# A change to a kernel

A Trainium2 kernel in Tile for eight cores. Each change is traced through the code before it is run; then its result is given, and at the end why.

## The inputs

From the reference program:

~~~python
D_MODEL = 2048
BATCH = 1
SEQ = 1024
DEPTH = 1
CTX_LEN = 256
GRID_W = 64
D_MIX = D_MODEL
D_RWKV = D_MIX // 2
D_POOL = D_MIX - D_RWKV
HEAD_DIM = 64
N_HEADS = D_RWKV // HEAD_DIM
N_DIR = 2
LORA_W = 64
LORA_A = 64
POOL_WINDOWS = (2, 4, 8, 16)
N_POOL_GROUPS = len(POOL_WINDOWS)
POOL_GROUP = D_POOL // N_POOL_GROUPS
N_SHIFT = 3 * D_RWKV + N_DIR * (LORA_W + LORA_A)
O_G_RWKV = N_SHIFT
O_POOL = O_G_RWKV + D_RWKV
O_G_POOL = O_POOL + D_POOL
D_IN = O_G_POOL + D_POOL
RMS_EPS = 1e-6
LNX_EPS = 64e-5
kernel_name = "hybrid_rwkv7_pool_parallel_heads"
_first_inputs = setup_float32
_narrow_inputs = setup_float32
~~~

The reference program's inputs, by name, type and shape, before any split over the cores:

~~~text
x: bfloat16 [1, 1024, 2048]
c: bfloat16 [1, 2048]
ctx: bfloat16 [1, 256, 2048]
c_ctx: bfloat16 [2048]
norm_g: bfloat16 [1, 2048]
w_ada: bfloat16 [1, 2048, 6144]
b_ada: bfloat16 [1, 6144]
w_in: bfloat16 [1, 2048, 6400]
shift_mu: bfloat16 [1, 2, 3328]
w0: bfloat16 [1, 2, 1024]
w_up: bfloat16 [1, 2, 64, 1024]
a0: bfloat16 [1, 2, 1024]
a_up: bfloat16 [1, 2, 64, 1024]
k_k: bfloat16 [1, 1024]
k_a: bfloat16 [1, 1024]
r_k: bfloat16 [1, 16, 64]
lnx_g: bfloat16 [1, 1024]
lnx_b: bfloat16 [1, 1024]
w_pool: bfloat16 [1, 4, 256, 256]
pool_scale: bfloat16 [1, 1024]
w_out: bfloat16 [1, 2048, 2048]
final_g: bfloat16 [2048]
~~~

## The kernel

This version passes the check below. Parts that the changes do not touch are left out, as marked.

~~~python
import numpy as np
import ml_dtypes
from concourse import bass, mybir
BF = mybir.dt.bfloat16
F32 = mybir.dt.float32
ACTF = mybir.ActivationFunctionType
ALU = mybir.AluOpType
NB = ml_dtypes.bfloat16
KAP = float(np.exp(-0.5))
GROUPS = [list(range(8))]
O_LORA = 3072
O_G = 3328
O_P = 4352
O_GP = 5376
def input_shard_spec():
    ax = ("core_a", "core_b", "hbm")
    return {
# ... lines 18 to 28 left out
        "pool_scale": (None, ax),
        "w_pool": (None, ("core_a", "core_b"), None, "hbm"),
    }
def _consts():
    eye = np.eye(128, dtype=np.float32)
    i64 = np.concatenate([np.eye(64), np.eye(64)], 0).astype(np.float32)
# ... lines 35 to 41 left out
    for d in (0, 1):
        st = up_s if d == 0 else up_s.T
        inc = up_i if d == 0 else up_i.T
        blocks[d] = [inc, inc, st * b16, st.T * b16, st.T * (1 - b16), st.T]
# ... lines 46 to 49 left out
    cst = np.concatenate([eye, i64, bd, cm, mask, ones2], 1)
    pools = []
    for w in (2, 4, 8, 16):
# ... lines 53 to 58 left out
        pools.append(np.kron(np.eye(2), m))
    return cst.astype(NB), np.stack(pools).astype(NB).reshape(4 * 128, 128)
C_EYE, C_I64, C_BD, C_CM, C_MASK, C_ON2, C_END = 0, 128, 192, 320, 448, 832, 834
def kernel(tc, ins, outs):
# ... lines 63 to 65 left out
    cst_d = nc.inline_tensor(cst_np, name="cst_tab")
    pm_d = nc.inline_tensor(pool_np, name="pool_tab")
    pid = nc.partition_id()
    from contextlib import ExitStack
    es = ExitStack()
    with es:
        big = es.enter_context(tc.sbuf_pool(name="big", bufs=1))
# ... lines 73 to 78 stand in the diff
        def psum(shape, tag, dt=F32):
            if tag == "fl" and not phase2:
                rotp.append(rotp.pop(0))
                tag = rotp[-1]
            if tag in ("fl", "st"):
                return ps.tile([128, 512], F32, name="ps_" + tag, tag=tag, bufs=1)
            if tag == "pj":
# ... lines 86 to 91 stand in the diff
                    inst.ins, dep.ins.name, mybir.DependencyInfo(mybir.DependencyClass.Sync, mybir.DependencyReason.DATA), reason="order"
                )
        KB = 1024
        XT = [big.tile([128, 8, 8, 160], BF, name=f"XT{i}", offset=20 * KB * i) for i in range(2)]
        WOFF = {6: 40, 7: 44, 1: 48, 2: 52, 0: 56, 3: 60, 4: 64, 5: 68}
        W = {b: big.tile([128, 16, 128], BF, name=f"W{b}", offset=o * KB) for b, o in WOFF.items() if o < 56}
        def wtile(b):
            W[b] = big.tile([128, 16, 128], BF, name=f"W{b}", offset=WOFF[b] * KB)
        WADA = big.tile([128, 16, 2, 256], BF, name="WADA", offset=72 * KB)
        Z_SCP, Z_DW, Z_PT, Z_AR, Z_WT, Z_RAW = 72 * KB, 87 * KB, 92 * KB, 98 * KB + 512, 118 * KB + 512, 128 * KB + 512
        xo = big.tile([128, 2048], BF, name="xo", offset=Z_AR)
        xc = big.tile([128, 2048], BF, name="xc", offset=Z_AR + 4 * KB)
        xn = big.tile([128, 2048], BF, name="xn", offset=Z_AR + 8 * KB)
        XO = [big.tile([128, 8, 160], BF, name=f"XO{i}", offset=Z_AR + 12 * KB + 2560 * i) for i in range(2)]
        junk = big.tile([128, 2048], BF, name="junk", offset=Z_WT)
        LG = big.tile([128, 8, 2, 160], BF, name="LG", offset=Z_WT + 4 * KB)
        nc.sync.dma_start(out=xo[:], in_=ins["x"][0, :, :])
        nc.sync.dma_start(out=xc[0:32, :], in_=ins["ctx"][0, :, :])
        cst = sb.tile([128, C_END], BF, name="cst")
        nc.scalar.dma_start(out=cst[:], in_=cst_d[:, :])
        eye = cst[:, C_EYE : C_EYE + 128]
        i64 = cst[:, C_I64 : C_I64 + 64]
# ... lines 114 to 118 left out
        def vecs(lst, eng, nm):
            vr = sb.tile([64, 128], BF, name="vr" + nm)
            n = 0
            for name, src, rows, dst in lst:
                o = vr[n : n + rows, :]
                eng.dma_start(out=o if dst is None else dst(o), in_=src)
                row[name] = (nm, n)
# ... lines 126 to 129 left out
        vr1, n1 = vecs(
            [
                ("c", r128(ins["c"][0, :]), 16, None),
                ("cc", r128(ins["c_ctx"][:]), 16, None),
                ("ng", r128(ins["norm_g"][0, :]), 16, None),
# ... lines 135 to 138 left out
        bada = sb.tile([2, 3, 256], BF, name="bada")
        nc.scalar.dma_start(
            out=bada[:],
            in_=ins["b_ada"][:, :].rearrange("o (j c) -> o j c", j=3)[:, :, bass.ds(pid * 256, 256)].to_broadcast([2, 3, 256]),
        )
        VT = {}
        def vtrans(vr, n, nm):
            vps = psum([128, 64], "pj", BF)
            nc.tensor.transpose(vps[:, 0:n], vr[0:n, :], eye[0:n, 0:n])
            V = sb.tile([128, 64], F32, name="V" + nm)
            nc.vector.tensor_copy(V[:, 0:n], vps[:, 0:n])
            VT[nm] = V
        def col(name, j=0, n=1):
            nm, b = row[name]
            return VT[nm][:, b + j : b + j + n]
        def wada(j, dst):
            return nc.sync.dma_start(
                out=dst, in_=ins["w_ada"][0, :, bass.ds(pid * 256 + 2048 * j, 256)].rearrange("(k p) c -> p k c", p=128)
            )
        def wload(blk, eng=None):
# ... lines 159 to 188 left out
        ph = sb.tile([128, 16], F32, name="ph")
# ... lines 190 to 192 left out
        for src, P in ((xo, 128), (xc, 32)):
            ss = tp.tile([128, 1], F32, name="ss", tag="ss")
            nc.scalar.activation(junk[0:P, :], src[0:P, :], ACTF.Square, accum_out=ss[0:P, :])
            nc.vector.tensor_scalar(out=ss[0:P, :], in0=ss[0:P, :], scalar1=1.0 / 2048, scalar2=1e-6, op0=ALU.mult, op1=ALU.add)
            rs = tp.tile([128, 1], F32, name="rs", tag="rs")
# ... lines 198 to 200 left out
        for (src, P, dst0), rs in zip(((xo, 128, 0), (xc, 32, 128)), rss):
            nc.vector.tensor_scalar(out=xn[0:P, :], in0=src[0:P, :], scalar1=rs[0:P, :], scalar2=None, op0=ALU.mult)
            for g in range(4):
# ... lines 204 to 207 left out
                eng = nc.vector.tensor_copy if g % 2 == 0 else nc.scalar.copy
                xot.append(eng(XO[g // 2][:, (g % 2) * 4 : (g % 2) * 4 + 4, dst0 : dst0 + P], tps[:]))
        vtrans(vr1, n1, "1")
        cs = sb.tile([128, 16, 2], BF, name="cs")
        for i, nm in enumerate(("c", "cc")):
# ... lines 213 to 218 left out
        onb = sb.tile([1, 128], BF, name="onb")
# ... lines 220 to 231 left out
        MA = big.tile([2, 8, 512], F32, name="MA", offset=56 * KB)
        with tc.collective(replica_groups=GROUPS, shared_outs=[XT[0][:], MA[:], XT[1][:]], sems=3) as cc:
            i0 = cc.remote_dma_broadcast_einops(XT[0][:], XO[0][:], remote_sem=cc.sems[0], repeat="R p k t -> S p R k t")
            i1 = cc.remote_dma_broadcast_einops(MA[:], mo[:], remote_sem=cc.sems[1], repeat="R p f -> S p R f")
            i2 = cc.remote_dma_broadcast_einops(XT[1][:], XO[1][:], remote_sem=cc.sems[2], repeat="R p k t -> S p R k t")
            cc.wait_inc(cc.sems[0], i0, acquire=[XT[0][:]])
            cc.wait_inc(cc.sems[1], i1, acquire=[MA[:]])
            cc.wait_inc(cc.sems[2], i2, acquire=[XT[1][:]])
        MSC = sb.tile([128, 16, 2], F32, name="MSC")
        MSH = sb.tile([128, 16, 2], F32, name="MSH")
# ... lines 242 to 253 left out
        msh = nc.vector.tensor_copy(MSH[:].rearrange("p (r b) i -> p r b i", b=2), mtp[:, :, 0, :, :])
# ... lines 255 to 282 left out
        after(nc.sync.dma_start(out=wpl[:], in_=ins["w_pool"][0, 0, :, :].rearrange("(k p) c -> p k c", p=128)), msh)
        pm = sb.tile([128, 128], BF, name="pm")
        after(nc.sync.dma_start(out=pm[:], in_=pm_d[bass.ds((pid // 2) * 128, 128), :]), msh)
        wup = sb.tile([128, 128], BF, name="wup")
        aup = sb.tile([128, 128], BF, name="aup")
        after(nc.sync.dma_start(out=wup[:], in_=ins["w_up"][0, :, :, :].rearrange("d r c -> (d r) c")), msh)
        after(nc.sync.dma_start(out=aup[:], in_=ins["a_up"][0, :, :, :].rearrange("d r c -> (d r) c")), msh)
# ... lines 290 to 297 left out
        def ts(o, i, s1, s2):
            nc.vector.tensor_scalar(out=o, in0=i, scalar1=s1, scalar2=s2, op0=ALU.mult, op1=ALU.add)
        for d in range(2):
            ts(dnew(f"w0h{d}"), col("w0", d), 0.5, 0.0)
            ts(dnew(f"a0h{d}"), col("a0", d), 0.5, 0.0)
        ts(dnew("kah"), col("k_a"), 0.5, 0.0)
        ts(dnew("ka1"), col("k_a"), -0.5, 1.0)
        ts(dnew("nkk"), col("k_k"), -1.0, 0.0)
        DG = sb.tile([128, 5, 3, 128], BF, name="DG")
        for bi, (nm, j) in enumerate((("r", 0), ("k", 0), ("v", 0), ("l", 0), ("l", 1))):
            m0, m1 = (col("mul", j), col("mul", 2 + j)) if nm == "l" else (col("mu", "rkv".index(nm)), col("mu", 3 + "rkv".index(nm)))
            t = dnew(f"mt{bi}")
            nc.vector.tensor_tensor(out=t, in0=m0, in1=m1, op=ALU.add)
            ts(t, t, -1.0, 1.0)
            for q, s in enumerate((t, m0, m1)):
                nc.vector.tensor_scalar(out=DG[:, bi, q, :], in0=eye, scalar1=s, scalar2=None, op0=ALU.mult)
        BONW = sb.tile([128, 128], BF, name="BONW")
        nc.vector.tensor_scalar(out=BONW[:], in0=bdones, scalar1=col("r_k"), scalar2=None, op0=ALU.mult)
        ON2V = sb.tile([128, 2], BF, name="ON2V")
        nc.vector.tensor_scalar(out=ON2V[:], in0=ones2, scalar1=1.0 / 64, scalar2=None, op0=ALU.mult)
        rowz = sb.tile([128, 1024], BF, name="gsil")
        gpsil = sb.tile([128, 1024], BF, name="gpsil")
        RAW = {}
        def raw(nm, off):
            t = big.tile([128, 1284], BF, name="raw_" + nm, offset=off)
            for c0 in (0, 257, 258, 1283):
                after(nc.gpsimd.memset(t[:, c0 : c0 + 1], 0.0), *pows)
            RAW[nm] = t
# ... lines 326 to 331 left out
        def raw_out(t, g, p):
            if g < 0:
                nc.scalar.copy(t[:, 1:257], p)
            else:
                nc.scalar.copy(t[:, 259 + 512 * g : 259 + 512 * g + 512], p)
        SPAN = {-1: (1, 256, 0), 0: (259, 512, 256), 1: (771, 512, 768)}
        def shift(t, bi, g):
            o, nn, _ = SPAN[g]
            p = psum([128, nn], "pj")
            for q, dlt in enumerate((0, -1, 1)):
                nc.tensor.matmul(p[:], lhsT=DG[:, bi, q, :], rhs=t[:, o + dlt : o + dlt + nn], start=(q == 0), stop=(q == 2))
            return p
        def proj_g(blk, g):
            t = psum([128, 512], "fl")
# ... lines 346 to 351 left out
            done.add((blk, g))
            yield
        def lora_g():
            LO = sb.tile([128, 2, 160], BF, name="LO")
            lps = psum([128, 512], "fl")[:, 0:320].rearrange("p (j t) -> p j t", j=2)
            for j in range(2):
                for k in range(16):
                    nc.tensor.matmul(
                        lps[:, j, :], lhsT=W[6 + j][:, k, :], rhs=XT[k // 8][:, bass.ds(pid, 1), k % 8, :], start=(k == 0), stop=(k == 15)
                    )
                yield
            nc.vector.tensor_copy(LO[:], lps)
            with tc.collective(replica_groups=GROUPS, shared_outs=[LG[:]], sems=1) as cc:
                inc = cc.remote_dma_broadcast_einops(LG[:], LO[:], remote_sem=cc.sems[0], repeat="R p j t -> S p R j t")
                cc.wait_inc(cc.sems[0], inc, acquire=[LG[:]])
# ... lines 367 to 372 stand in the diff
                    tps = psum([128, 512], "pj", BF)
                    for j in range(4):
                        nc.tensor.transpose(tps[:, 128 * j : 128 * j + 128], WPR[:, k + j, c2 * 128 : (c2 + 1) * 128], eye)
                    (nc.scalar.copy if c2 else nc.vector.tensor_copy)(WPT[:, c2, k * 128 : k * 128 + 512], tps[:])
                yield
            for kg in range(4):
                wps = psum([128, 4, 128], "pj")
                for j in range(4):
                    k = kg * 4 + j
# ... lines 382 to 385 left out
                (nc.scalar.copy if kg % 2 else nc.vector.tensor_copy)(W[5][:, kg * 4 : kg * 4 + 4, :], wps[:])
                yield
            done.add("fold")
        done = set()
        WPR = big.tile([128, 16, 256], BF, name="WPR", offset=72 * KB)
        nc.sync.dma_start(
            out=WPR[:], in_=ins["w_in"][0, :, bass.ds((pid // 2) * 256 + O_P, 256)].rearrange("(k p) c -> p k c", p=128)
# ... lines 393 to 398 stand in the diff
            raw(f"l{n_}", Z_PT + 2592 * n_)
        firsts = [(1, -1), (1, 0), (1, 1)]
        fps = [psum([128, 256 if g < 0 else 512], "pj")[:] for _, g in firsts]
        for k in range(16):
            for (blk, g), p in zip(firsts, fps):
                pmm(p, blk, g, k)
        for (blk, g), p in zip(firsts, fps):
            raw_out(RAW["rkv"[blk]], g, p)
        AR = [big.tile([128, 20, 2, 64], BF, name=f"AR{d}", offset=Z_AR + 5 * d * KB) for d in range(2)]
        BK = [big.tile([128, 20, 2, 64], BF, name=f"BK{d}", offset=Z_AR + (10 + 5 * d) * KB) for d in range(2)]
        for d in range(2):
            after(nc.gpsimd.memset(AR[d][:, 0:4, 0, :], 0.0), *pows)
        DEC = sb.tile([128, 20, 2], F32, name="DEC")
        MD = sb.tile([128, 20, 2, 2], F32, name="MD")
        VB = sb.tile([128, 20, 2, 64], BF, name="VB")
        after(nc.gpsimd.memset(VB[:], 0.0), *pows)
        VA = sb.tile([128, 16, 2, 2, 64], BF, name="VA")
        after(nc.gpsimd.memset(VA[:], 0.0), *pows)
        vs = sb.tile([128, 1280], BF, name="vs")
        rkd = sb.tile([128, 1024], BF, name="rkd")
        smask = sb.tile([128, 520], BF, name="smask")
        after(nc.gpsimd.memset(smask[:], 1.0), *pows)
        for cix in range(8):
            nc.gpsimd.memset(smask[:, cix * 65 : cix * 65 + 1], 0.0)
        PT = {}
        ksf = sb.tile([128, 1280], BF, name="ksf")
        kkf = sb.tile([128, 1280], BF, name="kkf")
        def lora_shift():
            yield "lora"
            for j in range(2):
                t = RAW[f"l{j}"]
                nc.gpsimd.tensor_copy(t[:, 1:257].rearrange("p (r t) -> p r t", r=8), LG[:, :, j, 128:160])
                (nc.scalar.copy if j else nc.vector.tensor_copy)(t[:, 259:1283].rearrange("p (r t) -> p r t", r=8), LG[:, :, j, 0:128])
            DT["w"] = big.tile([128, 1280], BF, name="DWT", offset=Z_DW)
            DT["a"] = big.tile([128, 1280], BF, name="DAT", offset=Z_DW + 2560)
            yield
            for g in (-1, 0, 1):
                _, nn, t0 = SPAN[g]
                p = shift(RAW["l0"], 3, g)
                nc.scalar.activation(DT["w"][:, t0 : t0 + nn], p[:], ACTF.Tanh)
# ... lines 439 to 441 left out
            for nm, dt, z in (("cum", F32, 0), ("sgp", F32, 2080), ("ep", BF, 4160), ("em", BF, 5216)):
                PT[nm] = big.tile([128, 520], dt, name=nm, offset=Z_PT + z)
        DT = {}
        def prep_k(g):
            _, nn, t0 = SPAN[g]
            ks, kkn = ksf[:, t0 : t0 + nn], kkf[:, t0 : t0 + nn]
            p = shift(RAW["k"], 1, g)
            nc.scalar.copy(ks, p[:])
            sq = tp.tile([128, 512], BF, name="ksq", tag="ksq", bufs=1)
            nc.scalar.activation(sq[:, 0:nn], p[:], ACTF.Square, scale=col("k_k"))
            kn = tp.tile([128, 512], BF, name="kn", tag="kt", bufs=1)
# ... lines 453 to 455 left out
            np_ = psum([128, 8], "pj")
            for j in range(ntk):
                nc.tensor.matmul(np_[:, 2 * j : 2 * j + 2], lhsT=sq[:, 128 * j : 128 * j + 128], rhs=ones2, start=True, stop=True)
            nf = tp.tile([128, 8], F32, name="nf", tag="nf")
            nc.vector.tensor_scalar(out=nf[:, 0 : 2 * ntk], in0=np_[:, 0 : 2 * ntk], scalar1=1e-24, scalar2=None, op0=ALU.max)
            nr = tp.tile([128, 8], F32, name="nr", tag="nr")
            nc.gpsimd.tensor_tensor(out=nr[:, 0 : 2 * ntk], in0=nf[:, 0 : 2 * ntk], in1=ph[:, 0 : 2 * ntk], op=ALU.pow)
            nrb = tp.tile([128, 8, 64], BF, name="nrb", tag="nrb")
            nc.vector.tensor_copy(nrb[:, 0 : 2 * ntk, :], nr[:, 0 : 2 * ntk].unsqueeze(2).to_broadcast([128, 2 * ntk, 64]))
            yield
            yield
            rp = psum([128, nn], "pj")
# ... lines 468 to 477 left out
        def prep_v(g):
# ... lines 479 to 481 left out
            _, nn, t0 = SPAN[g]
# ... lines 483 to 497 left out
        def prep(g):
# ... lines 499 to 501 left out
            _, nn, t0 = SPAN[g]
# ... lines 503 to 506 left out
            def t2(nm, dt=BF, w=None):
                return tp.tile([128, 512 if w is None else w], dt, name=nm, tag=nm, bufs=1)
# ... lines 509 to 513 left out
            for d in range(2):
# ... lines 515 to 519 left out
                nc.scalar.activation(th[:, 0:nn], zp[:], ACTF.Tanh, scale=0.5, bias=dc(f"w0h{d}"))
                ta = t2("ta")
                nc.scalar.activation(ta[:, 0:nn], ap_[:], ACTF.Tanh, scale=0.5, bias=dc(f"a0h{d}"))
                na = t2("na")
                nc.vector.tensor_scalar(out=na[:, 0:nn], in0=ta[:, 0:nn], scalar1=-0.5, scalar2=-0.5, op0=ALU.mult, op1=ALU.add)
                u = t2("u")
                nc.gpsimd.tensor_scalar(out=u[:, 0:nn], in0=ta[:, 0:nn], scalar1=dc("kah"), scalar2=dc("ka1"), op0=ALU.mult, op1=ALU.add)
                kd = t2(f"kd{d}")
                nc.gpsimd.tensor_tensor(out=kd[:, 0:nn], in0=ks, in1=u[:, 0:nn], op=ALU.mult)
                kds.append(kd)
# ... lines 530 to 538 left out
                nc.vector.tensor_scalar(
# ... lines 540 to 544 left out
                    op1=ALU.add,
                )
                if d == 0:
                    nc.vector.tensor_tensor_scan(
                        out=cm[:, 0:w], data0=smask[:, 0:w], data1=sg[:, 0:w], initial=0.0, op0=ALU.mult, op1=ALU.add
                    )
                else:
                    nc.vector.tensor_tensor_scan(
# ... lines 553 to 557 left out
                        op1=ALU.add,
# ... lines 559 to 561 left out
                nc.scalar.activation(ep[:, 0:w], cm[:, 0:w], ACTF.Exp, scale=-KAP)
                nc.scalar.activation(em[:, 0:w], cm[:, 0:w], ACTF.Exp, scale=KAP)
# ... lines 564 to 572 left out
                nc.scalar.activation(dv, cv[:, :, tot], ACTF.Exp, scale=-KAP)
# ... lines 574 to 577 left out
                cs_ = slice(c0, c0 + nch)
                nc.vector.tensor_tensor(out=AR[d][:, cs_, 1, :], in0=v3(kkn), in1=epv[:, :, eo : eo + 64], op=ALU.mult)
                nc.vector.tensor_tensor(out=BK[d][:, cs_, 0, :], in0=v3(b_[:, 0:nn]), in1=emv[:, :, io : io + 64], op=ALU.mult)
                nc.vector.tensor_tensor(out=BK[d][:, cs_, 1, :], in0=v3(kd[:, 0:nn]), in1=emv[:, :, io : io + 64], op=ALU.mult)
                if g >= 0:
                    nc.vector.tensor_tensor(out=AR[d][:, cs_, 0, :], in0=v3(rs_[:, 0:nn]), in1=epv[:, :, io : io + 64], op=ALU.mult)
            if g >= 0:
                kt = t2("kt")
# ... lines 586 to 594 stand in the diff
            p = psum([128, 4, 128], "pj")
            for j in range(4):
                for d in range(2):
                    t0 = chunk(i0 + j, d) * 64
                    nc.tensor.matmul(p[64 * d : 64 * d + 64, j, :], lhsT=vs[:, t0 : t0 + 64], rhs=cmat, start=True, stop=True)
            for d in range(2):
                ds_ = slice(64 * d, 64 * d + 64)
                (nc.vector.tensor_copy if d else nc.scalar.copy)(VA[ds_, i0 % 16 : i0 % 16 + 4, :, d, :], p[ds_].rearrange("p i (h v) -> p i h v", h=2))
        SCP = WT = SBD = UB = None
        MX = [None, None]
        def setup2():
            nonlocal SCP, WT, SBD, UB
            SCP = big.tile([128, 20, 2, 3, 64], BF, name="SCP", offset=Z_SCP)
            WT = [big.tile([128, 20, 2, 64], BF, name=f"WT{d}", offset=Z_WT + 5 * d * KB) for d in range(2)]
            SBD = big.tile([128, 16, 2, 2, 64], BF, name="SBD", offset=40 * KB)
            UB = big.tile([128, 16, 2, 2, 64], BF, name="UB", offset=48 * KB)
            nc.gpsimd.memset(SBD[:, 0], 0.0)
            nc.gpsimd.memset(UB[:], 0.0)
        WO = {}
        def load_wo(rng):
            woffs = [4 * i for i in range(10)] + [60, 64, 68, 56, 128.5, 132.5]
            for n in rng:
                kk_ = (n + 8) % 16
                WO[kk_] = big.tile([128, 2048], BF, name=f"WO{kk_}", offset=int(woffs[n] * KB))
                nc.sync.dma_start(out=WO[kk_][:], in_=ins["w_out"][0, kk_ * 128 : kk_ * 128 + 128, :])
        def a2a(src, dst):
# ... lines 621 to 627 stand in the diff
            par = (i0 // 2) % 2
            for q in range(2):
                i = i0 + q
                for h in range(2):
                    hs = slice(64 * h, 64 * h + 64)
                    p = psum([128, 7, 64], "sc")
                    for d in range(2):
                        c = chunk(i, d)
                        o = p[64 * d : 64 * d + 64]
                        A_, B_, K_ = AR[d][hs, c, 1, :], BK[d][hs, c, 0, :], BK[d][hs, c, 1, :]
                        I_ = i64[hs, :]
                        mm(o[:, 3, :], lhsT=B_, rhs=A_, start=True, stop=True)
                        mm(o[:, 1, :], lhsT=B_, rhs=I_, start=True, stop=True)
                        mm(o[:, 0, :], lhsT=K_, rhs=I_, start=True, stop=True)
                        mm(o[:, 4, :], lhsT=A_, rhs=B_, start=True, stop=True)
# ... lines 643 to 649 stand in the diff
                for r in range(2):
                    p = psum([128, 2, nblk, 64], "nm%d" % r)
                    for j in range(2):
# ... lines 653 to 659 stand in the diff
            def at(res, r, j, q):
                return res[j][64 * r : 64 * r + 64, q]
            def t4v(r, j, q):
                return t4[64 * r : 64 * r + 64, j, q]
            def I_(r):
                return i64[64 * r : 64 * r + 64, :]
            def e1(r, j, q, o):
                t = t4v(r, j, q)
                N, L, I = t[:, 0, :], t[:, 1, :], I_(r)
# ... lines 669 to 674 left out
            def e2(r, j, q, o, cur=cur):
                t = at(cur, r, j, q)
                N, X, L = t[:, 0, :], t[:, 1, :], t[:, 2, :]
                mm(o[:, 0, :], lhsT=L, rhs=N, start=True, stop=True)
                mm(o[:, 1, :], lhsT=L, rhs=X, start=True, stop=False)
                mm(o[:, 1, :], lhsT=I_(r), rhs=X, start=False, stop=True)
# ... lines 681 to 683 left out
            def e3(r, j, q, o, cur=cur):
                t = at(cur, r, j, q)
                N, X, L = t[:, 0, :], t[:, 1, :], t[:, 2, :]
                mm(o[:, 0, :], lhsT=L, rhs=X, start=True, stop=False)
                mm(o[:, 0, :], lhsT=I_(r), rhs=X, start=False, stop=True)
# ... lines 689 to 691 left out
            def e4(r, j, q, o, cur=cur):
                t = at(cur, r, j, q)
                X, L = t[:, 0, :], t[:, 1, :]
                mm(o[:, 0, :], lhsT=L, rhs=X, start=True, stop=False)
                mm(o[:, 0, :], lhsT=I_(r), rhs=X, start=False, stop=True)
            cur = stage(1, e4)
            yield
            def e5(r, j, q, o, cur=cur):
                X = at(cur, r, j, q)[:, 0, :]
                t = t4v(r, j, q)
                mm(o[:, 0, :], lhsT=t[:, 2, :], rhs=X, start=True, stop=True)
                mm(o[:, 1:3, :], lhsT=X, rhs=t[:, 2:4, :], start=True, stop=True)
                mm(o[:, 3, :], lhsT=X, rhs=SCP[64 * r : 64 * r + 64, i0 + q, j, 2, :], start=True, stop=True)
# ... lines 705 to 715 left out
            for d in range(2):
                p = psum([128, 2, 2, 64], "nm%d" % d)
# ... lines 718 to 723 left out
                eng = nc.scalar.copy if d == 0 else nc.vector.tensor_copy
                eng(WT[d][:, i0 : i0 + 2, :, :], p[:])
            yield
        YSr = []
        def yscore():
            YS = big.tile([128, 16, 2, 2, 64], BF, name="YS", offset=Z_DW)
            YSr.append(YS)
            for c0 in (8, 12, 4, 16):
                for h in range(2):
                    hs = slice(64 * h, 64 * h + 64)
                    p = psum([128, 4, 2, 64], "sc")
                    for j in range(4):
                        for d in range(2):
                            o = p[64 * d : 64 * d + 64, j]
                            R_ = AR[d][hs, c0 + j, 0, :]
                            mm(o[:, 0, :], lhsT=BK[d][hs, c0 + j, 0, :], rhs=R_, start=True, stop=True)
                            mm(o[:, 1, :], lhsT=BK[d][hs, c0 + j, 1, :], rhs=R_, start=True, stop=True)
                    nc.vector.tensor_tensor(
                        out=YS[:, c0 - 4 : c0, h, :, :],
                        in0=p[:],
                        in1=m3[:, 0:2, :].unsqueeze(1).to_broadcast([128, 4, 2, 64]),
# ... lines 745 to 749 left out
        def step(i):
            st = psum([128, 512], "st")[:, 0:256].rearrange("p (a b) -> p a b", a=2)
# ... lines 752 to 755 left out
            nc.vector.tensor_tensor(
                out=UB[:, i % 16],
                in0=st[:, 0, :].rearrange("p (h v) -> p h v", h=2).unsqueeze(2).to_broadcast([128, 2, 2, 64]),
                in1=ones2.unsqueeze(1).unsqueeze(3).to_broadcast([128, 2, 2, 64]),
# ... lines 760 to 766 left out
            for h in range(2):
                mm(st[64 * h : 64 * h + 64, 1, :], lhsT=SCP[:, i, h, 0, :], rhs=f2(VA[:, i % 16, h]), start=False, stop=False)
            for h in range(2):
                mm(st[64 * h : 64 * h + 64, 1, :], lhsT=SCP[:, i, h, 1, :], rhs=f2(UB[:, i % 16, h]), start=False, stop=True)
            nc.vector.tensor_tensor(
                out=SBD[:, (i + 1) % 16],
                in0=st[:, 1, :].rearrange("p (d v) -> p d v", d=2).unsqueeze(2).to_broadcast([128, 2, 2, 64]),
                in1=MD[:, i].unsqueeze(3).to_broadcast([128, 2, 2, 64]),
# ... lines 775 to 781 stand in the diff
                return t.rearrange("p (q n) -> p q n", q=2)
            while "mixp" not in done:
                adv()
            YS = YSr[0]
            yp = psum([128, 8, 64], "sc")
            for j, c in enumerate(chs):
# ... lines 788 to 798 left out
            yb = tp.tile([128, 512], BF, name="yb", tag="rs_", bufs=1)
            nc.vector.tensor_copy(yb[:], y2)
            sq = tp.tile([128, 512], BF, name="ysq", tag="kd0", bufs=1)
            nc.scalar.activation(sq[:], y2, ACTF.Square)
            np_ = psum([128, 8], "sc")
            for j in range(4):
                mm(np_[:, 2 * j : 2 * j + 2], lhsT=sq[:, 128 * j : 128 * j + 128], rhs=ON2V[:], start=True, stop=True)
            nf = tp.tile([128, 8], F32, name="nf", tag="nf")
            nc.vector.tensor_scalar(out=nf[:], in0=np_[:], scalar1=64e-5, scalar2=None, op0=ALU.add)
            nr = tp.tile([128, 8], F32, name="nr", tag="nr")
            nc.gpsimd.tensor_tensor(out=nr[:], in0=nf[:], in1=ph[:, 0:8], op=ALU.pow)
            yield
            bp = psum([128, 512], "sc")
            mm(bp[:], lhsT=BONW[:], rhs=lat(rkd[:]), start=True, stop=True)
            bo = tp.tile([128, 512], BF, name="bo", tag="u", bufs=1)
            nc.vector.tensor_tensor(out=q2(bo[:]), in0=q2(bp[:]), in1=lat(vs[:, 256:1280]), op=ALU.mult)
            nrb = tp.tile([128, 8, 64], BF, name="nrb", tag="nrb")
            nc.vector.tensor_copy(nrb[:], nr[:].unsqueeze(2).to_broadcast([128, 8, 64]))
            rp = psum([128, 512], "sc")
            for j in range(4):
                mm(rp[:, 128 * j : 128 * j + 128], lhsT=nrb[:, 2 * j : 2 * j + 2, :].rearrange("p a b -> p (a b)"), rhs=eye, start=True, stop=True)
            yn = tp.tile([128, 512], BF, name="yn", tag="kd1", bufs=1)
            nc.vector.tensor_tensor(out=yn[:], in0=rp[:], in1=yb[:], op=ALU.mult)
            yield
            yg = tp.tile([128, 512], BF, name="yg", tag="kt", bufs=1)
            nc.vector.tensor_scalar(out=yg[:], in0=yn[:], scalar1=col("lnx_g"), scalar2=col("lnx_b"), op0=ALU.mult, op1=ALU.add)
# ... lines 825 to 831 stand in the diff
            )
            yield
        def filler():
            for g in range(2):
                for blk, dst in ((3, rowz), (4, gpsil)):
                    p = psum([128, 512], "fl")[:]
# ... lines 838 to 841 left out
                    th = tp.tile([128, 512], BF, name="gth", tag="gth", bufs=1)
                    nc.scalar.activation(th[:], p[:], ACTF.Tanh, scale=0.5)
                    sg_ = th
                    nc.vector.tensor_scalar(out=sg_[:], in0=th[:], scalar1=0.5, scalar2=0.5, op0=ALU.mult, op1=ALU.add)
                    nc.vector.tensor_tensor(out=dst[:, 512 * g : 512 * g + 512], in0=p[:], in1=sg_[:], op=ALU.mult)
                yield "fold"
                p = psum([128, 512], "fl")[:]
# ... lines 849 to 852 left out
                yc = tp.tile([128, 512], BF, name="yc", tag="gth", bufs=1)
                nc.scalar.copy(yc[:], p)
                yield
                tq = psum([128, 4, 128], "sc", BF)
                for j in range(4):
                    nc.tensor.transpose(tq[:, j, :], yc[:, 128 * j : 128 * j + 128], eye)
                yt = tp.tile([128, 4, 128], BF, name="yt", tag="yt", bufs=1)
                nc.scalar.copy(yt[:], tq[:])
                yield
# ... lines 862 to 875 stand in the diff
            done.add("mixp")
# ... lines 877 to 888 stand in the diff
                try:
# ... lines 890 to 896 stand in the diff
                if pend and (len(act) == 0 or (len(act) < 3 and act[-1][2] >= 3)):
                    i0 = pend.pop(0)
                    act.append([unit(i0), i0, 0])
                for n_, u in enumerate(list(act)):
                    try:
                        next(u[0])
                        u[2] += 1
                    except StopIteration:
                        act.remove(u)
# ... lines 906 to 916 stand in the diff
            for g in gens:
                if callable(g):
                    g()
                else:
                    yield from g
        def run(streams, bulk):
# ... lines 923 to 925 left out
            while streams:
                for st in list(streams):
                    if st[1] is None or st[1] in done:
                        try:
                            st[1] = next(st[0])
                        except StopIteration:
                            streams.remove(st)
                adv()
        nonlocal_bulk = [None]
        def adv():
            if nonlocal_bulk[0] is not None:
                try:
                    w = next(nonlocal_bulk[0])
                    assert w is None or w in done, w
                except StopIteration:
                    nonlocal_bulk[0] = None
        def mdec(a, b):
            for h in range(2):
                nc.gpsimd.tensor_tensor(
                    out=MD[:, a:b, :, h], in0=DEC[:, a:b, :], in1=bdones[:, 64 * h : 64 * h + 1].unsqueeze(1).to_broadcast([128, b - a, 2]), op=ALU.mult
# ... lines 946 to 973 left out
        while "fold" not in done:
            adv()
        setup2()
        run([chain(prep_v(1), prep(1)), drive([0, 2], 4, [])], None)
        mdec(4, 20)
        for i0 in range(4, 20, 4):
            vtok(i0)
        phase2.append(1)
# ... lines 982 to 1039 stand in the diff
~~~

## The check

Each version is built for the chip and then run in the instruction-level simulator with its race detector on. The run must end, and the outputs must be finite and agree with the reference within bounds. A version can fail by a data race, a semaphore race, a deadlock, NaN or inf, wrong values, a read of memory that it has not written, or a refusal by the build. The simulator fills memory that was never written with NaN and refuses most reads of bytes that still belong to an earlier tile. Tile gives a tile its slot at its first write; tiles of one tag take their slots in the order in which the code first writes them, while other ready work may be reordered; a deadlock over slots is found when the kernel is built.

## Change 1, to the kernel above

~~~diff
--- before.py
+++ after.py
@@ -73,6 +73,11 @@
         sb = es.enter_context(tc.sbuf_pool(name="sb", bufs=1))
         tp = es.enter_context(tc.sbuf_pool(name="tp", bufs=2))
         ps = es.enter_context(tc.psum_pool(name="ps", bufs=2))
+        dp = es.enter_context(tc.tile_pool(name="dr", bufs=1, space=bass.MemoryType.DRAM))
+        XD = dp.tile([128, 2048], BF, name="XD")
+        XG = dp.tile([8, 128, 2048], BF, name="XG")
+        GTD = dp.tile([8, 256], BF, name="GTD")
+        GAD = dp.tile([8, 128, 1024], BF, name="GAD")
         rot = ["sc", "nm0", "nm1"]
         rotp = ["fl", "st"]
         phase2 = []
@@ -86,6 +91,7 @@
                 rot.append(rot.pop(0))
                 tag = rot[-1]
             return ps.tile(shape, dt, name="ps_" + tag, tag=tag, bufs=1 if tag in ("fl", "st") else 2)
+        mm = nc.tensor.matmul
         def after(inst, *deps):
             for dep in deps:
                 tc.add_manual_dep(
@@ -367,6 +373,17 @@
             done.add("lora")
             yield
         def fold_g():
+            gto = sb.tile([1, 256], BF, name="gto")
+            gps = psum([2, 256], "fl")[0:1, 0:256]
+            for k in range(16):
+                mm(gps, lhsT=cs[:, k, 0:1], rhs=WADG[:, k, :], start=(k == 0), stop=(k == 15))
+            nc.vector.tensor_tensor(out=gto[:], in0=gps, in1=bada[0:1, 2, :], op=ALU.add)
+            with tc.collective(replica_groups=GROUPS, shared_outs=[GTD[:], XG[:]], sems=2) as cc:
+                i0 = cc.remote_dma_broadcast_einops(GTD[:], gto[:], remote_sem=cc.sems[0], repeat="R p f -> S (p R) f")
+                i1 = cc.remote_dma_broadcast_einops(XG[:], XD[:], remote_sem=cc.sems[1], repeat="R p f -> S R p f")
+                cc.wait_inc(cc.sems[0], i0, acquire=[GTD[:]])
+                cc.wait_inc(cc.sems[1], i1, acquire=[XG[:]])
+            yield
             WPT = big.tile([128, 2, 2048], BF, name="WPT", offset=Z_WT)
             for k in range(0, 16, 4):
                 for c2 in range(2):
@@ -393,6 +410,9 @@
         )
         wload(3)
         wload(4)
+        WADG = big.tile([128, 16, 256], BF, name="WADG", offset=80 * KB)
+        after(wada(2, WADG[:]), msh)
+        after(nc.sync.dma_start(out=XD[:], in_=ins["x"][0, :, :]), msh)
         for n_, nm in enumerate("rkv"):
             raw(nm, Z_RAW + 2592 * n_)
         for n_ in range(2):
@@ -586,9 +606,7 @@
                 nc.gpsimd.tensor_tensor(out=kt[:, 0:nn], in0=kds[0][:, 0:nn], in1=kds[1][:, 0:nn], op=ALU.add)
                 nc.gpsimd.tensor_tensor(out=rkd[:, t0 - 256 : t0 - 256 + nn], in0=kt[:, 0:nn], in1=rs_[:, 0:nn], op=ALU.mult)
             yield
-        MIXR = gpsil[:].rearrange("p (s t) -> p s t", s=8)
         MIXP = sb.tile([128, 8, 128], BF, name="MIXP")
-        gto = sb.tile([2, 256], BF, name="gto")
         def chunk(i, d):
             return i if d == 0 else (3 - i if i < 4 else 23 - i)
         def vtok(i0):
@@ -621,7 +639,6 @@
             with tc.collective(replica_groups=GROUPS, shared_outs=[dst[:]], sems=1) as cc:
                 inc = cc.remote_dma_broadcast_einops(dst[:], src, remote_sem=cc.sems[0], rearrange="R p S c -> S p R c")
                 cc.wait_inc(cc.sems[0], inc, acquire=[dst[:]])
-        mm = nc.tensor.matmul
         m3 = mask.rearrange("p (a b) -> p a b", b=64)
         def unit(i0):
             t4 = tp.tile([128, 2, 2, 4, 64], BF, name="t4", tag="t4", bufs=3)
@@ -643,7 +660,7 @@
                         mm(o[:, 5:7, :], lhsT=A_, rhs=BK[d][hs, c, :, :], start=True, stop=True)
                         mm(o[:, 2, :], lhsT=A_, rhs=I_, start=True, stop=True)
                     nc.vector.tensor_tensor(out=t4[:, h, q, :, :], in0=p[:, 3:7, :], in1=m3[:, 2:6, :], op=ALU.mult)
-                    nc.scalar.copy(SCP[:, i, h, :, :], p[:, 0:3, :])
+                    nc.gpsimd.tensor_copy(SCP[:, i, h, :, :], p[:, 0:3, :])
                 yield
             def stage(nblk, emit, dst=None):
                 res = []
@@ -653,7 +670,7 @@
                         for q in range(2):
                             emit(r, j, q, p[64 * j : 64 * j + 64, q])
                     t = tp.tile([128, 2, 4, 64], BF, name="nl%d" % r, tag="nl%d" % r, bufs=4)
-                    eng = nc.scalar.copy if r == 0 else nc.vector.tensor_copy
+                    eng = nc.scalar.copy if r == 0 or nblk == 4 else nc.vector.tensor_copy
                     eng(t[:, :, 0:nblk, :], p[:])
                     res.append(t)
                 return res
@@ -775,7 +792,7 @@
                 op=ALU.mult,
             )
             yield
-        def post(sel, chs):
+        def post(sel, chs, o0):
             def lat(t):
                 return t.rearrange("p (q n) -> p q n", q=4)[:, sel, :]
             def q2(t):
@@ -825,7 +842,7 @@
             ys = tp.tile([128, 512], BF, name="ys", tag="b_", bufs=1)
             nc.vector.tensor_tensor(out=ys[:], in0=yg[:], in1=bo[:], op=ALU.add)
             nc.vector.tensor_tensor(
-                out=lat(gpsil[:]),
+                out=q2(gpsil[:, o0 : o0 + 512]),
                 in0=q2(ys[:]),
                 in1=lat(rowz[:]),
                 op=ALU.mult,
@@ -862,14 +879,17 @@
                 q = psum([128, 512], "fl")
                 for j in range(4):
                     mm(q[:, 128 * j : 128 * j + 128], lhsT=yt[:, j, :], rhs=pm[:], start=True, stop=True)
-                nc.vector.scalar_tensor_tensor(
-                    out=MIXP[:, 4 * g : 4 * g + 4, :],
-                    in0=q[:].rearrange("p (a b) -> p a b", b=128),
-                    scalar=col("pool_scale"),
-                    in1=gpsil[:, 512 * g : 512 * g + 512].rearrange("p (a b) -> p a b", b=128),
-                    op0=ALU.mult,
-                    op1=ALU.mult,
-                )
+                for hh in range(2):
+                    ab = (1 - hh) if g == 0 else hh
+                    o = 512 * g + 256 * hh
+                    nc.vector.scalar_tensor_tensor(
+                        out=MIXP[:, 4 * g : 4 * g + 4, 64 * ab : 64 * ab + 64],
+                        in0=q[:, 256 * hh : 256 * hh + 256].rearrange("p (a b) -> p a b", b=64),
+                        scalar=col("pool_scale"),
+                        in1=gpsil[:, o : o + 256].rearrange("p (a b) -> p a b", b=64),
+                        op0=ALU.mult,
+                        op1=ALU.mult,
+                    )
                 yield
             load_wo(range(0, 10))
             MX[1] = big.tile([128, 8, 128], BF, name="MX1", offset=96 * KB)
@@ -877,12 +897,122 @@
             a2a(MIXP[:], MX[1])
             load_wo(range(10, 16))
             yield
+        TT = {}
+        def tables():
+            z = Z_AR + 10 * KB
+            for nm, dt, o in (("gtb", BF, 0), ("xt", BF, 2), ("yo", BF, 4), ("yf", F32, 6)):
+                TT[nm] = big.tile([128, 1024], dt, name="t_" + nm, offset=z + o * KB)
+            TT["fg"] = [tp.tile([128, 512], BF, name="fg%d" % q, tag=t, bufs=1) for q, t in enumerate(("gth", "yt"))]
+            gt = GTD[:].rearrange("(o r) c -> o (r c)", o=1)
+            for h in range(2):
+                hs = slice(64 * h, 64 * h + 64)
+                nc.sync.dma_start(out=TT["gtb"][hs, :], in_=gt[:, 1024 * h : 1024 * h + 1024].to_broadcast([64, 1024]))
+                for q in range(2):
+                    o = 1024 * h + 512 * q
+                    nc.sync.dma_start(out=TT["fg"][q][hs, :], in_=ins["final_g"][o : o + 512].unsqueeze(0).to_broadcast([64, 512]))
+            i64f = sb.tile([128, 64], F32, name="i64f")
+            nc.vector.tensor_copy(i64f[:], i64)
+            TT["i64f"] = i64f
+        def xload(ab):
+            xg = XG[:].rearrange("r (b t) c -> (r b) t c", b=2)
+            ci = (pid + 4) if ab == 0 else (pid + (pid // 4) * 8)
+            for h in range(2):
+                nc.sync.dma_start(
+                    out=TT["xt"][64 * h : 64 * h + 64, :],
+                    in_=xg[bass.ds(ci, 1), :, 1024 * h : 1024 * h + 1024].rearrange("o t c -> (o t) c"),
+                )
+        def wo_mm(p, src, a, q, ts_, first):
+            for r in range(8):
+                for h in range(2):
+                    mm(
+                        p[64 * h : 64 * h + 64, :],
+                        lhsT=src[:, r, ts_],
+                        rhs=WO[a * 8 + r][:, 1024 * h + 512 * q : 1024 * h + 512 * q + 512],
+                        start=(first and r == 0),
+                        stop=(not first and r == 7),
+                    )
+                if r % 2 == 1:
+                    yield
+        def finish(ab):
+            tsl = slice(64 * ab, 64 * ab + 64)
+            tags = ("fl", "fl") if ab == 0 else ("nm0", "nm1")
+            o0 = 256 if ab == 0 else 0
+            if ab == 0:
+                while "mixp" not in done:
+                    adv()
+                yield from post(slice(1, 3), list(range(8, 16)), o0)
+                tables()
+            else:
+                yield from post(slice(0, 4, 3), [4, 5, 6, 7, 16, 17, 18, 19], o0)
+            mx = big.tile([128, 8, 64], BF, name="MXR%d" % ab, offset=95 * KB if ab == 0 else Z_WT)
+            a2a(gpsil[:, o0 : o0 + 512].rearrange("p (s t) -> p s t", s=8), mx)
+            if ab == 0:
+                xload(0)
+            yield
+            if ab == 0:
+                pw = [psum([128, 512], tags[0])]
+                yield from wo_mm(pw[0][:], MX[1], 1, 0, tsl, True)
+            else:
+                pw = [psum([128, 512], t) for t in tags]
+                for q in range(2):
+                    yield from wo_mm(pw[q][:], MX[1], 1, q, tsl, True)
+                while "A" not in done:
+                    yield
+            if ab == 1:
+                xload(1)
+            s2 = tp.tile([128, 2], F32, name="s2", tag="s2")
+            yo, yf = TT["yo"], TT["yf"]
+            for q in range(2):
+                if q == len(pw):
+                    pw.append(psum([128, 512], tags[1]))
+                    yield from wo_mm(pw[1][:], MX[1], 1, 1, tsl, True)
+                yield from wo_mm(pw[q][:], mx, 0, q, slice(0, 64), False)
+                qs = slice(512 * q, 512 * q + 512)
+                nc.vector.tensor_tensor(out=yf[:, qs], in0=pw[q][:], in1=TT["gtb"][:, qs], op=ALU.mult)
+                (nc.vector if q == 1 else nc.gpsimd).tensor_tensor(out=yf[:, qs], in0=yf[:, qs], in1=TT["xt"][:, qs], op=ALU.add)
+                nc.scalar.activation(yo[:, qs], yf[:, qs], ACTF.Square, accum_out=s2[:, q : q + 1])
+                yield
+            sp = psum([128, 2], "sc")
+            for q in range(2):
+                for h in range(2):
+                    mm(sp[64 * h : 64 * h + 64, 0:1], lhsT=TT["i64f"][:], rhs=s2[:, q : q + 1], start=(q == 0), stop=(q == 1))
+            for q in range(2):
+                qs = slice(512 * q, 512 * q + 512)
+                (nc.gpsimd if q == 0 else nc.vector).tensor_tensor(out=yf[:, qs], in0=yf[:, qs], in1=TT["fg"][q][:], op=ALU.mult)
+            s1 = tp.tile([128, 1], F32, name="s1", tag="ss")
+            nc.vector.tensor_scalar(out=s1[:], in0=sp[:, 0:1], scalar1=1.0 / 2048, scalar2=1e-6, op0=ALU.mult, op1=ALU.add)
+            r1 = tp.tile([128, 1], F32, name="r1", tag="rs")
+            nc.gpsimd.tensor_tensor(out=r1[:], in0=s1[:], in1=ph[:, 0:1], op=ALU.pow)
+            yield
+            nc.vector.tensor_scalar(out=yo[:, 0:512], in0=yf[:, 0:512], scalar1=r1[:], scalar2=None, op0=ALU.mult)
+            nc.scalar.activation(yo[:, 512:1024], yf[:, 512:1024], ACTF.Copy, scale=r1[:])
+            if ab == 0:
+                with tc.collective(replica_groups=GROUPS, shared_outs=[GAD[:]], sems=1) as cc:
+                    inc = cc.remote_dma_broadcast_einops(GAD[:], yo[:], remote_sem=cc.sems[0], repeat="R p f -> S R p f")
+                    cc.wait_inc(cc.sems[0], inc, acquire=[GAD[:]])
+                for h in range(2):
+                    nc.sync.dma_start(
+                        out=out[0, 256:768, 1024 * h : 1024 * h + 1024].rearrange("(r t) c -> r t c", r=8), in_=GAD[:, 64 * h : 64 * h + 64, :]
+                    )
+                done.add("A")
+            else:
+                GB = big.tile([128, 8, 1024], BF, name="GB", offset=72 * KB)
+                with tc.collective(replica_groups=GROUPS, shared_outs=[GB[:]], sems=1) as cc:
+                    inc = cc.remote_dma_broadcast_einops(GB[:], yo[:], remote_sem=cc.sems[0], repeat="R p f -> S p R f")
+                    cc.wait_inc(cc.sems[0], inc, acquire=[GB[:]])
+                for a in range(2):
+                    for h in range(2):
+                        (nc.scalar if h else nc.sync).dma_start(
+                            out=out[0, 768 * a : 768 * a + 256, 1024 * h : 1024 * h + 1024].rearrange("(r t) c -> t r c", r=4),
+                            in_=GB[64 * h : 64 * h + 64, 4 * a : 4 * a + 4, :],
+                        )
+            yield
         ready = set()
         st_ = {"i": 0, "cur": None}
         def step_adv(last, extra):
             if st_["cur"] is None and st_["i"] < last and st_["i"] in ready:
                 if st_["i"] == 16:
-                    extra.append(post(slice(1, 3), list(range(8, 16))))
+                    extra.append(finish(0))
                 st_["cur"] = step(st_["i"])
                 st_["i"] += 1
             if st_["cur"] is not None:
@@ -890,7 +1020,10 @@
                     next(st_["cur"])
                 except StopIteration:
                     st_["cur"] = None
-                    step_adv(last, extra)
+                    if st_["i"] == 20:
+                        extra.append(finish(1))
+                    else:
+                        step_adv(last, extra)
         def drive(pend, last, extra):
             act = []
             while pend or act or st_["i"] < last or st_["cur"] or extra:
@@ -906,11 +1039,12 @@
                         ready.update((u[1], u[1] + 1))
                     if n_ == 0:
                         step_adv(last, extra)
-                if extra:
+                for e in list(extra) * (2 if st_["i"] > 15 else 1):
                     try:
-                        next(extra[0])
+                        next(e)
                     except StopIteration:
-                        extra.pop(0)
+                        if e in extra:
+                            extra.remove(e)
                 yield
                 step_adv(last, extra)
         def chain(*gens):
@@ -982,58 +1116,3 @@
         run([drive(list(range(4, 20, 2)), 20, [yscore()])], None)
         while nonlocal_bulk[0] is not None:
             adv()
-        WADG = big.tile([128, 16, 256], BF, name="WADG", offset=Z_AR + 10 * KB)
-        wada(2, WADG[:])
-        gps = psum([2, 256], "fl")[0:2, 0:256]
-        for k in range(16):
-            mm(gps, lhsT=cs[:, k, :], rhs=WADG[:, k, :], start=(k == 0), stop=(k == 15))
-        nc.vector.tensor_tensor(out=gto[:], in0=gps, in1=bada[:, 2, :], op=ALU.add)
-        GTR = big.tile([2, 8, 256], BF, name="GTR", offset=72 * KB)
-        with tc.collective(replica_groups=GROUPS, shared_outs=[GTR[:]], sems=1) as cc:
-            inc = cc.remote_dma_broadcast_einops(GTR[:], gto[:], remote_sem=cc.sems[0], repeat="R p f -> S p R f")
-            cc.wait_inc(cc.sems[0], inc, acquire=[GTR[:]])
-        for _ in post(slice(0, 4, 3), [4, 5, 6, 7, 16, 17, 18, 19]):
-            pass
-        MX[0] = big.tile([128, 8, 128], BF, name="MX0", offset=Z_WT)
-        a2a(MIXR, MX[0])
-        GA = big.tile([128, 8, 2048], BF, name="GA", offset=72 * KB)
-        fgb = big.tile([128, 2048], BF, name="fgb", offset=Z_WT + 2 * KB)
-        nc.scalar.dma_start(out=fgb[:], in_=ins["final_g"][:].unsqueeze(0).to_broadcast([128, 2048]))
-        xo2 = big.tile([128, 2048], BF, name="xo2", offset=Z_WT + 6 * KB)
-        nc.sync.dma_start(out=xo2[:], in_=ins["x"][0, :, :])
-        gtb = big.tile([128, 2048], BF, name="gtb", offset=44 * KB)
-        for kg in range(4):
-            p = psum([128, 512], "sc")
-            mm(p[:], lhsT=onb[:], rhs=GTR[0:1, 2 * kg : 2 * kg + 2, :], start=True, stop=True)
-            nc.scalar.copy(gtb[:, 512 * kg : 512 * kg + 512], p[:])
-        yo = big.tile([128, 2048], BF, name="yo", offset=40 * KB)
-        s4 = sb.tile([128, 4], F32, name="s4")
-        yf = big.tile([128, 2048], F32, name="yf", offset=104 * KB)
-        for q in range(4):
-            p = psum([128, 512], "nm%d" % (q % 2))
-            i = 0
-            for a in (1, 0):
-                for r in range(8):
-                    mm(p[:], lhsT=MX[a][:, r, :], rhs=WO[a * 8 + r][:, 512 * q : 512 * q + 512], start=(i == 0), stop=(i == 15))
-                    i += 1
-            qs = slice(512 * q, 512 * q + 512)
-            nc.vector.tensor_tensor(out=yf[:, qs], in0=p[:], in1=gtb[:, qs], op=ALU.mult)
-            (nc.vector if q == 3 else nc.gpsimd).tensor_tensor(out=yf[:, qs], in0=yf[:, qs], in1=xo2[:, qs], op=ALU.add)
-            nc.scalar.activation(yo[:, qs], yf[:, qs], ACTF.Square, accum_out=s4[:, q : q + 1])
-            if q < 3:
-                nc.gpsimd.tensor_tensor(out=yf[:, qs], in0=yf[:, qs], in1=fgb[:, qs], op=ALU.mult)
-        q3 = slice(1536, 2048)
-        nc.vector.tensor_tensor(out=yf[:, q3], in0=yf[:, q3], in1=fgb[:, q3], op=ALU.mult)
-        s1 = tp.tile([128, 1], F32, name="s1", tag="ss")
-        nc.vector.tensor_reduce(out=s1[:], in_=s4[:], axis=mybir.AxisListType.X, op=ALU.add)
-        nc.vector.tensor_scalar(out=s1[:], in0=s1[:], scalar1=1.0 / 2048, scalar2=1e-6, op0=ALU.mult, op1=ALU.add)
-        r1 = tp.tile([128, 1], F32, name="r1", tag="rs")
-        nc.gpsimd.tensor_tensor(out=r1[:], in0=s1[:], in1=ph[:, 0:1], op=ALU.pow)
-        nc.vector.tensor_scalar(out=yo[:, 0:1280], in0=yf[:, 0:1280], scalar1=r1[:], scalar2=None, op0=ALU.mult)
-        nc.scalar.activation(yo[:, 1280:2048], yf[:, 1280:2048], ACTF.Copy, scale=r1[:])
-        with tc.collective(replica_groups=GROUPS, shared_outs=[GA[:]], sems=1) as cc:
-            (recv,) = cc.sems
-            inc = cc.remote_dma_broadcast_einops(GA[:], yo[:], remote_sem=recv, repeat="R p f -> S p R f")
-            cc.wait_inc(recv, inc, acquire=[GA[:]])
-        for r in range(8):
-            (nc.sync if r % 2 == 0 else nc.scalar).dma_start(out=out[0, r * 128 : (r + 1) * 128, :], in_=GA[:, r, :])
~~~

### Trace

1. The hunks, in order.
   - Pool `dp` in DRAM with `XD`, `XG`, `GTD`, `GAD`.
   - `mm` moves up to stand before `after`.
   - `fold_g` computes the gate (`gto`, from `gps`, a PSUM tile of tag "fl") and gathers `GTD` and `XG` with two semaphores.
   - `WADG` is placed at 80 KB and loaded after `msh`, and `XD` is loaded.
   - `MIXR` and the old `gto` go.
   - In `unit`, the copy of `p[:, 0:3, :]` into `SCP` moves from ScalarE to GpSimd.
   - In `stage`, the engine for `nblk == 4` becomes ScalarE.
   - `post` takes `o0` and writes a contiguous half of `gpsil`. The `MIXP` columns are permuted.
   - New `tables`, `xload`, `wo_mm` and `finish`. `step_adv` and `drive` change, and the serial tail is removed.

2. `mm` and the gate. `mm = nc.tensor.matmul` is now bound before `fold_g` and every later user, so the name is defined. `gps = psum([2, 256], "fl")[0:1, 0:256]` takes a [128, 512] F32 tile, one 2 KiB bank. The matmul has `lhsT=cs[:, k, 0:1]`, which gives one output partition, and `rhs=WADG[:, k, :]`, which gives 256 columns. k=0 has start, k=1..14 have neither flag, and k=15 has stop. `gto` [1, 256] adds `bada[0:1, 2, :]` with one PSUM input on VectorE. The shapes match and the operands are legal for their engines.

3. Who writes `WADG`? `after(wada(2, WADG[:]), msh)` fills all 16 × 256 × 2 = 8192 bytes at 80..88 KB before `fold_g` is advanced. `WPR` takes 72..80 KB, so the two do not overlap. Does `DWT` collide? `Z_DW` is 87 KB, so `DWT` (2560 bytes) overlaps the last KiB of `WADG`. `DWT` is first written in `lora_shift` after "lora". Whether the gate matmuls are issued before that depends on the order of the bulk chain, which stands in lines 946 to 973, left out. No finding can rest on it.

4. The gathers. With p=1 and R=8, `"R p f -> S (p R) f"` yields 8 rows of 256, which is the shape of `GTD`. `"R p f -> S R p f"` yields [8, 128, 2048], which is the shape of `XG`. Each transfer has its own semaphore and `wait_inc`, acquiring its own tile, so neither count can satisfy the other wait. `XD` is written by the `nc.sync` DMA and read by the broadcast. It is a Tile tile, so that dependency is tracked.

5. The `SCP` copy. In `unit`, `p = psum([128, 7, 64], "sc")`. The helper returns `ps.tile(...)`, and `ps` is `es.enter_context(tc.psum_pool(name="ps", bufs=2))`. On the first trip, i0=0, q=0, h=0: the matmuls write blocks 3, 1, 0, 4, 5:7 and 2 of `p`, which is 7 × 64 × 4 = 1792 bytes of one bank, on both halves d=0 and d=1. VectorE then multiplies `p[:, 3:7, :]` into `t4`. Next comes `nc.gpsimd.tensor_copy(SCP[:, i, h, :, :], p[:, 0:3, :])`, with shape [128, 3, 64] on each side.

6. Is the source of that copy really PSUM? Between the allocation and the copy nothing rebinds `p`, and no SBUF staging tile is written. So the input is blocks 0..2 of the PSUM tile itself, 768 bytes per partition. The Trainium skill's PSUM page states that GpSimd has no read or write port into PSUM, and that any GpSimd operation with a PSUM operand fails the verifier of the compiler back end. The engine is named explicitly, not through `nc.any`, so nothing reroutes the copy.

7. Is the line reached? `run([chain(prep_v(1), prep(1)), drive([0, 2], 4, [])], None)` starts `unit(0)` and `unit(2)`, and `drive(list(range(4, 20, 2)), 20, [yscore()])` starts the rest. Each unit has 2 × 2 such copies: i0=0 gives i=0, 1, a middle unit i0=10 gives i=10, 11, and the last, i0=18, gives i=18, 19. There are 10 units, so 40 instructions, with no condition around them. Every build of the kernel contains them.

8. Do the other GpSimd lines in the diff touch PSUM? In `finish`, the add `(nc.vector if q == 1 else nc.gpsimd)` reads `yf` and `TT["xt"]`, both `big` tiles. The product with `TT["fg"]` reads SBUF. The `pow` reads `s1`, an SBUF tile to which VectorE has already moved `sp`. The product that reads `pw[q]` is on `nc.vector`. So the `SCP` copy stands alone in this.

9. `stage`: for `nblk == 4` both r=0 and r=1 use `nc.scalar.copy` on tiles "nm0" and "nm1". ScalarE reads PSUM legally, and `t[:, :, 0:4, :]` matches [128, 2, 4, 64].

10. `post` and the `MIXP` permutation. `finish(0)` uses chunks 8..15, latent columns 256..767, and writes `gpsil[:, 256:768]`. `finish(1)` uses chunks 4..7 and 16..19, and writes `gpsil[:, 0:512]`. Does the second write disturb the first transfer? The range 256:512 was the source of the first `a2a`, so a write-after-read dependency is tracked by Tile on that tile. In `filler`, g=0 with hh=0 sends columns 0..255 to ab=1, and hh=1 sends 256..511 to ab=0. g=1 sends 512..767 to ab=0 and 768..1023 to ab=1. The middle half goes to ab=0 both times, in agreement with `finish`.

11. Places in `big`. The four tables run from `Z_AR + 10` KB: 2 + 2 + 2 + 4 = 10 KB, ending exactly at `Z_WT`, over both `BK` tiles. `MXR0` takes 95..96 KB, between `YS` (87..95 KB) and `MX1` at 96 KB. `GB` takes 72..88 KB after the last step. Could a `unit` still read `BK` when `tables()` writes? Unit 18's score matmuls come in its first trips, and `tables()` follows all the yields of `post`. This stays open and is not a finding.

12. `xload`. With `XG` viewed as 16 chunks, ab=0 takes `pid + 4`, 4..11. ab=1 takes `pid + (pid // 4) * 8`, 0..3 and 12..15. All lie in 0..15. The output rows agree: 256..767 for A, and 0..255 with 768..1023 for B.

13. Weighing. The scheduling questions over `WADG` and `BK` are at most possible, and the one over `WADG` lies in omitted lines. The GpSimd copy out of a PSUM tile is certain on every schedule, is repeated 40 times, and is met before any run. The forecast is that the build refuses the kernel on that operand.

Verdict before the run: the build refuses it (chance of passing: 3 in 100).

### Result

The version was refused by the build.

~~~text
ValueError: I-1109 (InstTensorCopy): ins[0], tensor 'ps_sc_1095', is in PSUM, which the Pool engine (nc.gpsimd) cannot read or write, and the compiler refuses it. Issue this instruction on nc.vector or nc.scalar, or give it a tensor in SBUF
~~~

## Why change 1 failed

Another version passed the same check. Against the failing version:

~~~diff
--- before.py
+++ after.py
@@ -660,7 +660,7 @@
                         mm(o[:, 5:7, :], lhsT=A_, rhs=BK[d][hs, c, :, :], start=True, stop=True)
                         mm(o[:, 2, :], lhsT=A_, rhs=I_, start=True, stop=True)
                     nc.vector.tensor_tensor(out=t4[:, h, q, :, :], in0=p[:, 3:7, :], in1=m3[:, 2:6, :], op=ALU.mult)
-                    nc.gpsimd.tensor_copy(SCP[:, i, h, :, :], p[:, 0:3, :])
+                    nc.scalar.copy(SCP[:, i, h, :, :], p[:, 0:3, :])
                 yield
             def stage(nblk, emit, dst=None):
                 res = []
~~~

The fault is `nc.gpsimd.tensor_copy(SCP[:, i, h, :, :], p[:, 0:3, :])` in `unit`. Its input `p` comes from `psum([128, 7, 64], "sc")`, and the helper returns `ps.tile(..., name="ps_" + tag, ...)` from `tc.psum_pool`. So blocks 0 to 2, 768 bytes per partition, are still in PSUM when the copy reads them: nothing rebinds `p` and no SBUF tile stands between.

The message names this operand: `InstTensorCopy`, `ins[0]`, tensor `ps_sc_1095`, in PSUM, on the Pool engine. Of the GpSimd instructions that the change adds, it is the only one with a PSUM operand. It has no condition around it, so the first `unit` traced already emits it, and the build stops there.

The deciding rule is stated by the message and also by the Trainium skill's page on PSUM: GpSimd has no access to PSUM. Naming `nc.gpsimd` fixes the engine, so nothing reroutes the copy.

The repair line `nc.scalar.copy(SCP[:, i, h, :, :], p[:, 0:3, :])` restores what the kernel before the change had. ScalarE can read PSUM and write SBUF, so the cause itself is removed and the check is not merely silenced. The values and the destination are unchanged.

On a chip. The build refuses this version, so no program exists and nothing reaches a chip.

The trace in hindsight. The forecast was right. Step 6 decided it, by following `p` back to the PSUM pool and citing the rule on GpSimd; step 7 showed that the line is always reached, and its count holds: 10 units times 4 copies is 40.

Recounted: 1792 and 768 bytes in steps 5 and 6, `WADG` at 80 to 88 KB against `DWT` from 87 KB, the tables ending at 118.5 KB, chunks 4..11 and 0..3 with 12..15.

Steps 3 and 11 left two placement doubts open, the one in step 3 because of left-out lines. The passing version keeps both placements and passed the same check, so neither fails there.

To carry over. When a change moves a copy or elementwise instruction to `nc.gpsimd`, follow each operand back to the pool that allocated it: one that still lies in a PSUM tile is refused by the build.
